# A change to a kernel

A Trainium2 kernel in raw Bass. Each change is traced through the code before it is run; then its result is given, and at the end why.

## The inputs

From the reference program:

~~~python
D_MODEL = 1024
BATCH = 1
SEQ = 256
DEPTH = 1
DEC_BATCH = 1
DEC_SEQ = 1024
PAST_LEN = 512
GRID_W = 64
HEAD_DIM = 64
ATTN_SCALE = HEAD_DIM ** -0.5
EPS = 1e-6
NA_HEADS = 8
NA_WIDTH = NA_HEADS * HEAD_DIM
NA_KH = 8
NA_KW = 16
NA_QCB = 16
NA_KCB = 32
NA_NCB = GRID_W // NA_QCB
WA_Q_HEADS = 8
WA_KV_HEADS = 2
WA_GROUP = WA_Q_HEADS // WA_KV_HEADS
WA_WIDTH = WA_Q_HEADS * HEAD_DIM
WA_KV_WIDTH = WA_KV_HEADS * HEAD_DIM
WINDOW = 128
WA_BLOCK = 128
ROPE_HALF = HEAD_DIM // 2
ROPE_BASE = 10000.0
IN_SPLITS = (NA_WIDTH, NA_WIDTH, NA_WIDTH, NA_WIDTH,
             WA_WIDTH, WA_KV_WIDTH, WA_KV_WIDTH, WA_WIDTH,
             D_MODEL, D_MODEL)
D_IN = 4 * NA_WIDTH + 2 * WA_WIDTH + 2 * WA_KV_WIDTH + 2 * D_MODEL
kernel_name = "hybrid_natten_swa_diffusion_step"
_drawn_inputs = setup_inputs
def setup_inputs(seed: int = 0) -> dict:
    key = jax.random.key(seed)
    ks = jax.random.split(key, 20)
    f32 = jnp.float32
    nrm = lambda k, shp, s: jax.random.normal(k, shp, f32) * s
    return {
        "x_prompt": nrm(ks[0], (BATCH, SEQ, D_MODEL), 1.0),
        "x_sample": nrm(ks[1], (DEC_BATCH, DEC_SEQ, D_MODEL), 1.0),
        "cache_a_k": nrm(ks[2], (DEC_BATCH, DEPTH, PAST_LEN, NA_HEADS, HEAD_DIM), 1.0),
        "cache_a_v": nrm(ks[3], (DEC_BATCH, DEPTH, PAST_LEN, NA_HEADS, HEAD_DIM), 1.0),
        "cache_b_k": nrm(ks[4], (DEC_BATCH, DEPTH, PAST_LEN, WA_KV_HEADS, HEAD_DIM), 1.0),
        "cache_b_v": nrm(ks[5], (DEC_BATCH, DEPTH, PAST_LEN, WA_KV_HEADS, HEAD_DIM), 1.0),
        "c": nrm(ks[6], (DEC_BATCH, D_MODEL), 1.0),
        "c_ctx": nrm(ks[7], (D_MODEL,), 1.0),
        "w_ada": nrm(ks[8], (DEPTH, D_MODEL, 3 * D_MODEL), D_MODEL ** -0.5),
        "b_ada": nrm(ks[9], (DEPTH, 3 * D_MODEL), 0.02),
        "w_in": nrm(ks[10], (DEPTH, D_MODEL, D_IN), D_MODEL ** -0.5),
        "rpb_a": nrm(ks[11], (DEPTH, NA_HEADS, 2 * NA_KH - 1, 2 * NA_KW - 1), 0.1),
        "sink_b": nrm(ks[12], (DEPTH, WA_Q_HEADS), 0.5),
        "w_br_a": nrm(ks[13], (DEPTH, NA_WIDTH, D_MODEL), NA_WIDTH ** -0.5),
        "w_br_b": nrm(ks[14], (DEPTH, WA_WIDTH, D_MODEL), WA_WIDTH ** -0.5),
        "w_out": nrm(ks[15], (DEPTH, D_MODEL, D_MODEL), D_MODEL ** -0.5),
        "final_norm_g": 1.0 + nrm(ks[16], (D_MODEL,), 0.02),
    }
def setup_inputs(seed=0):
    import zlib
    import numpy as np
    out = dict(_drawn_inputs(seed))
    spreads = {}
    factors = {'cache_a_k': 3.364,
     'cache_a_v': 3.015,
     'cache_b_k': 3.808,
     'cache_b_v': 3.406,
     'rpb_a': 64.0,
     'sink_b': 28.856,
     'final_norm_g': 8.197}
    for name, (base, spread) in spreads.items():
        noise = np.random.default_rng([zlib.crc32(name.encode()), seed]).standard_normal(out[name].shape)
        drawn = base * np.exp(spread * noise) if base else spread * noise
        out[name] = __import__('jax').numpy.asarray(drawn.astype(out[name].dtype))
    for name, factor in factors.items():
        out[name] = (out[name] * factor).astype(out[name].dtype)
    return out
~~~

## The kernel

This version passes the check below. Parts that the changes do not touch are left out, as marked.

~~~python
from contextlib import ExitStack
import numpy as np
import concourse.bass as bass
from concourse import mybir
F32 = mybir.dt.float32
F32R = mybir.dt.float32r
ALU = mybir.AluOpType
ACT = mybir.ActivationFunctionType
AX = mybir.AxisListType
P = 128
D = 1024
KD = D // P
LAT, PROMPT = 1024, 256
TOK = LAT + PROMPT
PAST = 512
HD = 64
# ... lines 17 to 28 left out
NB = KR * KC
# ... lines 30 to 34 left out
VH = 10
UNIT = 320
UNITS = TOK // UNIT
GROUPS = [(0, 512), (512, 512), (1024, 256)]
GATE_BLOCKS = 24
GPP = 3
STEPS = 10
CHUNKS = [1, 1] + [4] * 8
CHUNK0 = [sum(CHUNKS[:s]) for s in range(STEPS)]
NCHUNK = sum(CHUNKS)
def split_mm(eng, out, lhs, rhs, n_k):
    for k in range(n_k):
        for i, (a, b) in enumerate(((0, 0), (0, 1), (1, 0))):
            mm = eng.matmul(out, lhs(a, k), rhs(b, k), start=(k == 0 and i == 0), stop=(k == n_k - 1 and i == 2))
    return mm
def front(nc, io, block, left, right, right_later, ident, scol, hm, wv, wkb, wt, wraw, craw, w_in, w_hi, w_lo):
# ... lines 51 to 77 stand in the diff
        sem(n) for n in ("h_done", "hi_done", "lo_done", "wv_hi", "wv_lo", "wk_hi", "wk_lo"))
# ... lines 79 to 92 stand in the diff
        return XG[g][0] * P, XG[g][1] * P
    @block.sync
    def _(sp):
        def load_x(g):
# ... lines 97 to 167 stand in the diff
                for part in range(2):
                    for kv in range(2):
                        sp.dma_start(io["kb_d"][kv, part], kst[kv * HD:(kv + 1) * HD, part, :].bitcast(F32)
# ... lines 171 to 192 stand in the diff
            if i >= 2:
                pe.wait_ge(h_done, i - 1)
            for t in range(XG[g][1]):
                mm = pe.transpose(t_ps[:, i % 2, t * P:(t + 1) * P], x(g)[:, t, k * P:(k + 1) * P], ident[:, :])
            mm.then_inc(xt_done, 1)
        def keys_chunk(g, k):
            t0, n = tokens(g)
            pe.wait_ge(lo_done, g * KD + k + 1)
            for i, (a, b) in enumerate(((0, 0), (0, 1), (1, 0))):
                mm = pe.matmul(k_ps[:, 0:n], wkb[:, a, k * P:(k + 1) * P], hm[:, b, k, t0:t0 + n],
                               start=(k == 0 and i == 0), stop=(k == KD - 1 and i == 2))
# ... lines 204 to 239 stand in the diff
            value_unit(u)
        for j in range(4):
            transposed(KD + 2 * j)
            transposed(KD + 2 * j + 1)
            value_unit(3 + j)
        value_unit(7)
        pe.wait_ge(k_raw, 1)
        for k in range(KD):
            keys_chunk(1, k)
        for j in range(4):
            value_unit(8 + j)
            transposed(2 * KD + 2 * j)
# ... lines 252 to 264 stand in the diff
            n = XG[g][0] + t
            if t == 0:
                act.wait_ge(x_in[g], 16)
            if n > 0:
                act.wait_ge(sq_done, n)
            act.activation(junk[:, :], x(g)[:, t, :], ACT.Square, accum_out=ss[:, n:n + 1]).then_inc(sq_done, 1)
        def root(g):
            t0, n = XG[g]
# ... lines 273 to 278 stand in the diff
            act.wait_ge(xt_done, i + 1)
            if i >= 2:
                act.wait_ge(lo_done, i - 1)
            act.activation(h32[:, i % 2, 0:n], t_ps[:, i % 2, 0:n], ACT.Identity,
                           bias=modf[:, k, stream:stream + 1], scale=modf[:, KD + k, stream:stream + 1]
                           ).then_inc(h_done, 1)
# ... lines 285 to 307 stand in the diff
        act.wait_ge(eps_set, 1)
# ... lines 309 to 327 stand in the diff
        for j in range(4):
            modulate(KD + 2 * j)
            modulate(KD + 2 * j + 1)
            value(3 + j)
        for t in range(XG[2][1]):
            square(2, t)
        root(2)
# ... lines 335 to 343 left out
        for u in range(16, 2 * TT):
            value(u)
    @block.vector
    def _(dve):
        def normalise(g):
            t0, n = XG[g]
            dve.wait_ge(rms_done, g + 1)
            dve.reciprocal(rstd[:, t0:t0 + n], rms[:, t0:t0 + n]).then_inc(rstd_done, 1)
            dve.wait_ge(rstd_done, g + 1)
# ... lines 353 to 358 stand in the diff
            dve.wait_ge(h_done, i + 1)
            dve.tensor_copy(hm[:, 0, k, t0:t0 + n], h32[:, i % 2, 0:n]).then_inc(hi_done, 1)
            dve.wait_ge(hi_done, i + 1)
            dve.tensor_tensor(hm[:, 1, k, t0:t0 + n], h32[:, i % 2, 0:n], hm[:, 0, k, t0:t0 + n].bitcast(F32),
                              ALU.subtract).then_inc(lo_done, 1)
        def keys(g):
            t0, n = tokens(g)
            dve.wait_ge(k_raw, g + 1)
            if g < 2:
                dve.wait_ge(table_in, 32)
                dve.tensor_tensor(rot[:, :], raw[:, :], cos[:, t0:t0 + n], ALU.mult).then_inc(k_cos, 1)
                dve.stream_shuffle(swp[:, :], raw[:, :], SWAP16).then_inc(k_swp, 1)
                dve.wait_ge(k_swp, g + 1)
                dve.tensor_tensor(swp[:, :], swp[:, :], sin[:, t0:t0 + n], ALU.mult).then_inc(k_sin, 1)
                dve.wait_ge(k_sin, g + 1)
                dve.wait_ge(k_cos, g + 1)
                dve.tensor_tensor(rot[:, :], rot[:, :], swp[:, :], ALU.add).then_inc(k_rot, 1)
                dve.wait_ge(k_rot, g + 1)
            else:
                dve.tensor_copy(kout[:, :], rot[:, 0:n]).then_inc(k_copy, 1)
            dve.tensor_copy(kst[:, 0, t0:t0 + n], rot[:, 0:n]).then_inc(k_hi, 1)
            dve.wait_ge(k_hi, g + 1)
# ... lines 381 to 408 stand in the diff
            parts(KD + 2 * j)
            parts(KD + 2 * j + 1)
            value(3 + j)
        keys(0)
        normalise(2)
        value(7)
        keys(1)
        for j in range(4):
            value(8 + j)
            parts(2 * KD + 2 * j)
            parts(2 * KD + 2 * j + 1)
        for u in range(12, 16):
            value(u)
        keys(2)
# ... lines 423 to 429 stand in the diff
    A = branch == "a"
    with ExitStack() as ctx:
        def sb(name, shape, dt=F32):
            return ctx.enter_context(nc.sbuf_tensor(f"{name}_{branch}", shape, dt))
        def ps(name, shape):
            return ctx.enter_context(nc.psum_tensor(f"{name}_{branch}", shape, F32))
        def sem(name):
            return nc.alloc_semaphore(name=f"{name}_{branch}")
        q1 = sb("q1", [P, 2, TOK], F32R)
        q2 = sb("q2", [P, 2, TOK], F32R)
        kk = sb("kk", [P, 2, TOK], F32R)
# ... lines 441 to 447 left out
        ost = sb("ost", [P, TOK])
# ... lines 449 to 460 left out
        else:
            band = sb("band", [P, 3, NB])
            cos, sin = sb("cos", [P, LAT]), sb("sin", [P, LAT])
            raw, swp, rot = sb("raw", [P, 512]), sb("swp", [P, 512]), sb("rot", [P, 512])
# ... lines 465 to 470 left out
        t_ps = ps("t_ps", [P, 2, 512])
# ... lines 472 to 492 left out
        def tile(i, part, k):
            return wt[:, SLOT[i], part, k * P:(k + 1) * P]
# ... lines 495 to 510 left out
        g_out = [sem("g_out0"), sem("g_out1")]
# ... lines 512 to 542 left out
        def _(sp):
            with sp.Fori(0, PAIRS) as p:
# ... lines 545 to 566 left out
                else:
                    kv = p // 2
                    sp.wait_ge(exp_done, p * 2 * STEPS)
                    for h in range(2):
                        for part in range(2):
                            r0 = HD * ((h + part) % 2)
                            sp.dma_start(kk[r0:r0 + HD, h, :].bitcast(F32), io["kb_d"][kv, part]).then_inc(kk_in, 16)
# ... lines 574 to 586 left out
                else:
                    v = io["v_d"][:, bass.ds(kv * 128 + 1024, 128)]
                    sp.dma_start(vw[:, :, :].bitcast(F32), v[0:LAT, :].rearrange("(t p) n -> p t n", p=P)).then_inc(vw_in, 16)
                    sp.dma_start(vp[:, :, :].bitcast(F32), v[LAT:TOK, :].rearrange("(t p) n -> p t n", p=P)).then_inc(vw_in, 16)
# ... lines 591 to 604 left out
        def _(pool):
# ... lines 606 to 612 left out
            with pool.Fori(0, PAIRS) as p:
                def bias(h, ty):
                    n = 3 * h + ty
                    pool.wait_ge(comb_in[n % 2], (p * 3 + n // 2 + 1) * 16)
                    for t in range(2):
# ... lines 618 to 620 left out
                        pool.tensor_tensor(c, rm, c, ALU.subtract).then_inc(comb_t, 1)
                        pool.wait_ge(comb_t, p * 12 + 2 * n + t + 1)
                        pool.tensor_tensor(c, c, cm, ALU.add).then_inc(comb_done, 1)
# ... lines 624 to 627 left out
        def _(pe):
            pe.wait_ge(w_lo, BEFORE)
            with pe.Fori(0, PAIRS) as p:
                pe.wait_ge(exp_done, p * 2 * STEPS)
                def project(n):
# ... lines 633 to 639 left out
                    mm = split_mm(pe, s_ps[:, bank, 0:tn], lambda a, k: tile(i, a, k),
                                  lambda b, k: hm[:, b, k, t0:t0 + tn], KD)
                    mm.then_inc(proj_done, 1)
                def unit(u):
# ... lines 644 to 647 left out
                    mm = split_mm(pe, d_ps[:, 0:UNIT], lambda a, k: tile(i, a, k),
                                  lambda b, k: hm[:, b, k, t0:t0 + UNIT], KD)
                    mm.then_inc(d_done, 1)
# ... lines 651 to 659 left out
                def scores(s):
# ... lines 661 to 670 left out
                    for t in range(2):
                        if s < 2:
                            mm = score(s, t, s_ps[:, 2 * t, 0:PROMPT], lambda h, r: kk[r, h, LAT:TOK])
                            continue
                        score(s, t, s_ps[:, 2 * t + s % 2, :], lambda h, r: kc[r, h, :])
                        if A:
                            j = (s - 2) % 4
                            mm = score(s, t, near_bank(s, t),
                                       lambda h, r: grid(kk[r, h, :], 4 * t, KR, KC0[j], KC))
                        else:
                            w0 = min(max(s - 3, 0), 5) * P
                            mm = score(s, t, near_bank(s, t), lambda h, r: kk[r, h, w0:w0 + NB])
                    mm.then_inc(s_done, 1)
                def transposes(s, c):
# ... lines 685 to 689 left out
                    for b, (kb, t) in enumerate(chunk_blocks(s)[c]):
                        mm = pe.transpose(t_ps[:, n % 2, b * P:(b + 1) * P], probs_block(s, t, kb), ident[:, :])
                    mm.then_inc(t_done, 1)
                def weighted(s, half):
# ... lines 694 to 712 left out
                    for n, (v, b0, c0, nb) in enumerate(work):
                        for part in range(2):
                            mm = pe.matmul(o_ps[:, c0 * P:(c0 + nb) * P], v, pt[:, part, b0 * P:(b0 + nb) * P],
                                           start=(half == 0 and n == 0 and part == 0),
                                           stop=((half == 1 or s < 2) and n == len(work) - 1 and part == 1),
                                           skip_group_check=True)
                    mm.then_inc(pvb_done if half else pva_done, 1)
# ... lines 720 to 744 left out
        def _(act):
# ... lines 746 to 753 left out
            with act.Fori(0, PAIRS) as p:
                def split_caches():
# ... lines 756 to 760 left out
                    act.activation(vc[:, :, :, 0:HD],
                                   craw[:, PAST:PAST + 4 * CH * HD].rearrange("p (b h c) -> p b h c", h=CH, c=HD),
                                   ACT.Copy).then_inc(cvh, 1)
                def projected(n):
# ... lines 765 to 768 left out
                    if A and n < 3:
                        act.activation(tiled(q1[0:HD, 0, tok]), rows(bank[0:HD, :]), ACT.Copy).then_inc(xa, 1)
                        act.wait_ge(xd, p * 9 + 2 * n + 1)
                        act.activation(tiled(q1[0:HD, 1, tok]), rows(bank[HD:P, :]), ACT.Copy).then_inc(xa, 1)
# ... lines 773 to 814 left out
                def gate_out(u):
                    act.wait_ge(g_done, p * GPP * UNITS + u + 1)
                    blk = (p + base) * GPP + u // UNITS
# ... lines 818 to 888 left out
        def _(dve):
# ... lines 890 to 893 left out
            with dve.Fori(0, PAIRS) as p:
# ... lines 895 to 1030 left out
                def add_halves(s):
# ... lines 1032 to 1037 left out
                    elif A:
                        h, j = (s - 2) // 4, (s - 2) % 4
                        dst = grid(ost[HD * h:HD * h + HD, :], 0, ROWS, QC * j, QC)
                        dve.tensor_tensor(dst, o_ps[0:HD, 0:2 * P].rearrange("p (r c) -> p r c", c=QC),
                                          otmp[0:HD, :].rearrange("p (r c) -> p r c", c=QC), ALU.add).then_inc(o_done, 1)
# ... lines 1043 to 1070 left out
def finish(nc, io):
    with ExitStack() as ctx:
        def sb(name, shape, dt=F32):
            return ctx.enter_context(nc.sbuf_tensor(f"{name}_f", shape, dt))
        def sem(name):
            return nc.alloc_semaphore(name=f"{name}_f")
# ... lines 1077 to 1089 left out
        ss, rms, rstd = sb("ss", [P, 2]), sb("rms", [P, 2]), sb("rstd", [P, 2])
        epsc = sb("eps", [P, 1])
        b_ps = ctx.enter_context(nc.psum_tensor("b_ps", [P, 2, 2, 512], F32))
        y_ps = ctx.enter_context(nc.psum_tensor("y_ps", [P, 2, D], F32))
# ... lines 1094 to 1096 left out
        silu_done, og_prod, og_hi, og_lo = (sem(n) for n in ("silu", "og_prod", "og_hi", "og_lo"))
# ... lines 1098 to 1101 left out
        gate_in, gain_in, eps_set = sem("gate_in"), sem("gain_in"), sem("eps_set")
        y_mm, gated, res, sq_done, rms_done, r_done, y_done = (
            sem(n) for n in ("y_mm", "gated", "res", "sq", "rms", "r", "y"))
# ... lines 1105 to 1114 left out
        def wait_split(eng, m):
            if m in DVE_TILES:
                eng.wait_ge(w_lo_dve, DVE_TILES.index(m) + 1)
            else:
                eng.wait_ge(w_lo_pool, POOL_TILES.index(m) + 1)
# ... lines 1120 to 1125 left out
        def _(sp):
# ... lines 1127 to 1152 left out
            def body(i, first, last):
# ... lines 1154 to 1158 left out
                if first:
                    load_w(WT - 2)
                    load_w(WT - 1)
                    sp.dma_start(gain[:, :], io["gain"].to_broadcast([P, D])).then_inc(gain_in, 16)
# ... lines 1163 to 1189 left out
        def _(act):
            def silu(i, n):
                act.wait_ge(oz_in[n % 2], (i * (PIECES // 2) + n // 2 + 1) * 32)
                act.activation(oz[:, n % 2, 1, :, :], oz[:, n % 2, 1, :, :], ACT.Silu).then_inc(silu_done, 1)
            def high(m):
                act.wait_ge(w_in[m % 4], (m // 4 + 1) * 16)
                act.activation(parts(m)[0], raw_w(m), ACT.Copy).then_inc(w_hi, 1)
# ... lines 1197 to 1206 left out
            act.wait_ge(eps_set, 1)
            def body(i, first, last):
                sigmoid(i, 0)
                for j in range(KD):
# ... lines 1211 to 1216 left out
                    act.activation(mg[:, 0, j, :], tp[:, j % 2, 0, :], ACT.Copy).then_inc(mg_hi, 1)
# ... lines 1218 to 1223 left out
                for e in range(2):
                    act.wait_ge(res, i * 4 + 2 * e + 2)
                    act.activation(x[:, e, :], y[:, e, :], ACT.Square, accum_out=ss[:, e:e + 1]).then_inc(sq_done, 1)
# ... lines 1227 to 1233 left out
        def _(pool):
            def og_low(i, n):
                pool.wait_ge(og_hi, i * PIECES + n + 1)
                pool.tensor_tensor(og[:, 1, 2 * n:2 * n + 2, :], oz[:, n % 2, 0, :, :],
                                   og[:, 0, 2 * n:2 * n + 2, :].bitcast(F32), ALU.subtract).then_inc(og_lo, 1)
            def lows(j):
                for m in EXTRA[j]:
                    if m in POOL_TILES:
                        pool.wait_ge(w_hi, m + 1)
                        hi, lo = parts(m)
                        pool.tensor_tensor(lo, raw_w(m), hi.bitcast(F32), ALU.subtract).then_inc(w_lo_pool, 1)
            pool.memset(epsc[:, :], EPS).then_inc(eps_set, 1)
# ... lines 1246 to 1264 left out
        def _(pe):
            def body(i, first, last):
# ... lines 1267 to 1279 left out
                for e in range(2):
                    for n in range(2):
                        if not first:
                            pe.wait_ge(gated, i * 4 + 2 * e + n - 3)
                        for k in range(KD):
# ... lines 1285 to 1288 left out
                            for q, (a, b) in enumerate(((0, 0), (0, 1), (1, 0))):
                                mm = pe.matmul(y_ps[:, e, n * 512:(n + 1) * 512], mg[:, a, k, e * P:(e + 1) * P],
                                               wo[:, b, k, n * 512:(n + 1) * 512],
                                               start=(k == 0 and q == 0), stop=(k == KD - 1 and q == 2))
                        mm.then_inc(y_mm, 1)
            turns(pe, body)
        @block.vector
        def _(dve):
            def gate_o(i, n):
                dve.wait_ge(silu_done, i * PIECES + n + 1)
                dve.tensor_tensor(oz[:, n % 2, 0, :, :], oz[:, n % 2, 0, :, :], oz[:, n % 2, 1, :, :], ALU.mult
# ... lines 1300 to 1304 left out
            def low(m):
                dve.wait_ge(w_hi, m + 1)
                hi, lo = parts(m)
                dve.tensor_tensor(lo, raw_w(m), hi.bitcast(F32), ALU.subtract).then_inc(w_lo_dve, 1)
# ... lines 1309 to 1319 left out
            def body(i, first, last):
                for j in range(KD):
# ... lines 1322 to 1324 left out
                    for br in range(2):
                        dve.wait_ge(b_done[br], i * KD + j + 1)
                        dve.tensor_tensor(tp[:, j % 2, br, :], b_ps[:, j % 2, br, 0:CT], gt[:, j % GSLOTS, br, :], ALU.mult
# ... lines 1328 to 1338 left out
                for e in range(2):
# ... lines 1340 to 1342 left out
                    for n in range(2):
                        half = slice(n * 512, (n + 1) * 512)
                        dve.wait_ge(y_mm, i * 4 + 2 * e + n + 1)
                        dve.tensor_tensor(y[:, e, half], y_ps[:, e, half], gate[:, half], ALU.mult).then_inc(gated, 1)
                        dve.wait_ge(gated, i * 4 + 2 * e + n + 1)
                        dve.tensor_tensor(y[:, e, half], y[:, e, half], x[:, e, half], ALU.add).then_inc(res, 1)
                    dve.wait_ge(rms_done, i * 2 + e + 1)
                    dve.reciprocal(rstd[:, e:e + 1], rms[:, e:e + 1]).then_inc(r_done, 1)
                    dve.wait_ge(r_done, i * 2 + e + 1)
                    dve.scalar_tensor_tensor(out=y[:, e, :], in0=y[:, e, :], scalar=rstd[:, e:e + 1], in1=gain[:, :],
                                             op0=ALU.mult, op1=ALU.mult).then_inc(y_done, 1)
            turns(dve, body)
def build(nc, io):
    w_in, w_hi, w_lo = (nc.alloc_semaphore(name=n) for n in ("w_in", "w_hi", "w_lo"))
    before = nc.snapshot_sems()
    def sb(stack, name, shape, dt=F32, side="left"):
        return stack.enter_context(nc.sbuf_tensor(name, shape, dt, side=side))
    def ps(stack, name, shape):
        return stack.enter_context(nc.psum_tensor(name, shape, F32))
    with ExitStack() as ctx:
        hm = sb(ctx, "h", [P, 2, KD, TOK], F32R)
        ident = sb(ctx, "ident_sb", [P, P])
# ... lines 1365 to 1385 stand in the diff
            later["v_ps"] = ps(first, "v_ps", [P, 4, 512])
            block = first.enter_context(nc.Block())
            front(nc, io, block, left, right, later, ident, small["scol"], hm, wv, wkb, wt, wraw, craw, w_in, w_hi, w_lo)
        pairs(nc, io, hm, ident, wt, wraw, craw, w_in, w_hi, w_lo, "a")
        nc.clear_and_free_semaphores(nc.allocated_since(before))
        nc.all_engine_barrier()
        pairs(nc, io, hm, ident, wt, wraw, craw, w_in, w_hi, w_lo, "b")
    finish(nc, io)
def constants():
    c = {"ident": np.eye(P, dtype=np.float32)}
# ... lines 1396 to 1410 left out
    half = HD // 2
    inv = (np.float32(10000.0) ** (-np.arange(0, half, 2, dtype=np.float32) / np.float32(half))).astype(np.float32)
# ... lines 1413 to 1415 left out
    cos, sin = np.cos(ang).astype(np.float32), np.sin(ang).astype(np.float32)
    c["cos"] = np.tile(np.concatenate([cos, cos], 1).reshape(HD, LAT), (2, 1))
# ... lines 1418 to 1420 left out
def layout(x_prompt, x_sample, cache_a_k, cache_a_v, cache_b_k, cache_b_v, c, c_ctx, w_ada, b_ada, w_in, rpb_a,
# ... lines 1422 to 1426 left out
    a["b_col"] = f(b_ada)[0, :2 * D].reshape(2 * KD, P).T
    a["b_gate"] = f(b_ada)[:, 2 * D:]
    a["w_ada"] = f(w_ada)[0]
    blocks = f(w_in)[0].reshape(KD, P, -1, P).transpose(2, 1, 0, 3).reshape(-1, P, D)
    a["w_q"] = np.concatenate([blocks[0:4], blocks[16:20], np.zeros_like(blocks[0:1])])
    a["w_ka"], a["w_kb"] = np.concatenate([blocks[4:8], np.zeros_like(blocks[0:1])]), blocks[20]
    a["w_gate"] = np.concatenate([blocks[12:16], blocks[22:26], blocks[26:42], np.zeros_like(blocks[0:1])])
    cols = f(w_in)[0].reshape(KD, P, -1).transpose(1, 0, 2)
    a["w_v"] = np.concatenate([cols[:, :, 1024:1536], cols[:, :, 2688:2816]], -1)
    a["w_br"] = np.concatenate([f(w)[0].reshape(4, P, KD, P).transpose(2, 1, 0, 3) for w in (w_br_a, w_br_b)], 2
                               ).reshape(KD, P, D)
    a["w_out"] = f(w_out)[0].reshape(KD, P, D).transpose(1, 0, 2)
# ... lines 1439 to 1447 left out
    a["bias"] = np.stack([np.stack([win[:, :, r0:r0 + KR, off + 16:off + 16 + KC].reshape(NA_HEADS, P, NB)
# ... lines 1449 to 1452 left out
SCRATCH = {"v_d": [TOK, VH * 2 * HD], "kb_d": [2, 2, HD, TOK], "gates_d": [GATE_BLOCKS, P, TOK],
# ... lines 1454 to 1461 left out
    io = {}
# ... lines 1463 to 1465 left out
        io[name] = nc.dram_tensor(name, shape, F32, kind="Internal").ap()
    for name, shape in OUTS.items():
        io[name] = nc.dram_tensor(name, shape, F32, kind="ExternalOutput").ap()
# ... lines 1469 to 1475 left out
~~~

## The check

Each version is built for the chip and then run in the instruction-level simulator with its race detector on. The run must end, and the outputs must be finite and agree with the reference within bounds. A version can fail by a data race, a semaphore race, a deadlock, NaN or inf, wrong values, a read of memory that it has not written, or a refusal by the build. The simulator fills memory that was never written with NaN and refuses most reads of bytes that still belong to an earlier tile.

## Change 1, to the kernel above

~~~diff
--- before.py
+++ after.py
@@ -51,27 +51,32 @@
     def sem(name):
         return nc.alloc_semaphore(name=name)
     ccol, bcol, modf, ss, rms, rstd, epsc = left["ccol"], left["bcol"], left["modf"], left["ss"], left["rms"], left["rstd"], left["epsc"]
-    x1, x2, h32 = left["x1"], left["x2"], left["h32"]
-    wada, x0, vraw = right["wada"], right["x0"], right["vraw"]
+    x1, x2, h32, pick = left["x1"], left["x2"], left["h32"], left["pick"]
+    wada, x0 = right["wada"], right["x0"]
     cos, sin, raw, swp, rot = (right_later[n] for n in ("cos", "sin", "raw", "swp", "rot"))
     kst, vst, vout, kout, gw = (right_later[n] for n in ("kst", "vst", "vout", "kout", "gw"))
     mod_ps, t_ps, k_ps, v_ps = (right_later[n] for n in ("mod_ps", "t_ps", "k_ps", "v_ps"))
     junk = left["junk"]
-    kraw = h32[:, :, :].rearrange("p a b -> p (a b)")
+    modrow = h32[0:2, :, :]
+    gacc = x1[:, 2:4, :]
     grow = sin[0:2, :]
     XG = [(0, 4), (4, 4), (8, 2)]
     CHUNK = [(g, k) for g in range(3) for k in range(KD)]
     TT = TOK // P
     HW = VH * HD // 2
-    GATE_AT = 11
-    TILE_AT = [13, 15, 17]
+    VK = [(0, 3), (3, 3), (6, 2)]
+    UNITS_V = [(t, 0) for t in range(4)] + [(t, 1) for t in range(4)] + [(t, n) for t in range(4, TT) for n in range(2)]
+    TILE_AT = [13, 15, 18]
     TILE_SLOT = [2, 0, 1]
-    small_in, ident_in, kraw_in, eps_set, table_in = (
-        sem(n) for n in ("small_in", "ident_in", "kraw_in", "eps_set", "table_in"))
+    GATE_AT = 9
+    RING = 8
+    SHIFT, KEYS, VALUES0, SCALE, VALUES1 = 0, 8, 9, 12, 20
+    small_in, ident_in, eps_set, pick_set, table_in = (
+        sem(n) for n in ("small_in", "ident_in", "eps_set", "pick_set", "table_in"))
     x_in = [sem(f"x_in{g}") for g in range(3)]
-    ada_in = [sem(f"ada_in{i}") for i in range(8)]
-    vraw_in = [sem(f"vraw_in{i}") for i in range(2)]
-    silu_done, ada_used, mod_ready = (sem(n) for n in ("silu_done", "ada_used", "mod_ready"))
+    ring_in = [sem(f"ring_in{i}") for i in range(RING)]
+    silu_done, ada_used, mod_row, mod_col, mod_ready = (
+        sem(n) for n in ("silu_done", "ada_used", "mod_row", "mod_col", "mod_ready"))
     sq_done, rms_done, rstd_done, xn_done, xt_done = (
         sem(n) for n in ("sq_done", "rms_done", "rstd_done", "xn_done", "xt_done"))
     h_done, hi_done, lo_done, wv_hi, wv_lo, wk_hi, wk_lo = (
@@ -79,14 +84,22 @@
     k_mm, k_raw, k_swp, k_cos, k_sin, k_rot, k_hi, k_lo, k_copy, k_out = (
         sem(n) for n in ("k_mm", "k_raw", "k_swp", "k_cos", "k_sin", "k_rot", "k_hi", "k_lo", "k_copy", "k_out"))
     mm_done, v_hi, v_lo, v_copy, vo_out = (sem(n) for n in ("v_mm", "v_hi", "v_lo", "v_copy", "vo_out"))
-    v_out = [sem(f"v_out{i}") for i in range(2)]
+    v_out = [sem(f"v_out{i}") for i in range(4)]
     wg_in = [sem(f"wg_in{i}") for i in range(2)]
-    gb_in, wg_used, g_row, g_out = sem("gb_in"), sem("wg_used"), sem("g_row"), sem("g_out")
+    gb_in, g_acc, g_mm, g_row, g_out = (sem(n) for n in ("gb_in", "g_acc", "g_mm", "g_row", "g_out"))
     def x(g):
         return (x0, x1, x2)[g]
-    def ada(i):
-        s = i % 8
+    def ring(n):
+        s = n % RING
         return wada[:, s, :] if s < 6 else x2[:, s - 6, :]
+    def ring_wait(eng, n):
+        eng.wait_ge(ring_in[n % RING], 16 * (n // RING + 1))
+    def values_raw(n):
+        k0, nk = VK[n % 3]
+        return ring(VALUES0 + n if n < 3 else VALUES1 + n - 3)[:, 0:nk * HW].rearrange("p (k c) -> p k c", c=HW)
+    def values_split(n, part):
+        k0, nk = VK[n % 3]
+        return wv[:, part, k0:k0 + nk, (n // 3) * HW:(n // 3 + 1) * HW]
     def wgate(kg):
         return (gw, craw)[kg % 2]
     def tokens(g):
@@ -97,71 +110,93 @@
             t0, n = XG[g]
             sp.dma_start(x(g)[:, :, :], io["x"][t0 * P:(t0 + n) * P, :].rearrange("(t p) d -> p t d", p=P)
                          ).then_inc(x_in[g], 16)
-        def load_ada(i):
-            if i >= 8:
-                sp.wait_ge(ada_used, i - 7)
-            k, half = i // 2, i % 2
-            sp.dma_start(ada(i), io["w_ada"][k * P:(k + 1) * P, half * D:(half + 1) * D]).then_inc(ada_in[i % 8], 16)
-        def load_v(k):
-            if k >= 2:
-                sp.wait_ge(wv_lo, k - 1)
-            sp.dma_start(vraw[:, k % 2, :], io["w_v"][:, k, :]).then_inc(vraw_in[k % 2], 16)
+        def load_ada(half, k):
+            n = (SHIFT, SCALE)[half] + k
+            if n >= SCALE and n - RING < KEYS:
+                sp.wait_ge(ada_used, n - RING + 1)
+            elif n >= SCALE and n - RING == KEYS:
+                sp.wait_ge(wk_lo, 1)
+            elif n >= SCALE:
+                sp.wait_ge(wv_lo, n - RING - VALUES0 + 1)
+            sp.dma_start(ring(n), io["w_ada"][k * P:(k + 1) * P, half * D:(half + 1) * D]).then_inc(ring_in[n % RING], 16)
+        def load_keys():
+            sp.wait_ge(ada_used, KEYS - RING + 1)
+            sp.dma_start(ring(KEYS), io["w_kb"]).then_inc(ring_in[KEYS % RING], 16)
+        def load_v(m):
+            n = VALUES0 + m if m < 3 else VALUES1 + m - 3
+            used = n - RING if n < SCALE else KD + n - RING - SCALE
+            sp.wait_ge(ada_used, used + 1)
+            k0, nk = VK[m % 3]
+            sp.dma_start(values_raw(m), io["w_v"][:, k0:k0 + nk, (m // 3) * HW:(m // 3 + 1) * HW]
+                         ).then_inc(ring_in[n % RING], 16)
         def load_gate(kg):
             if kg >= 2:
-                sp.wait_ge(wg_used, kg - 1)
+                sp.wait_ge(g_acc, 2 * (kg - 1))
             sp.dma_start(wgate(kg)[:, :], io["w_ada"][kg * P:(kg + 1) * P, 2 * D:3 * D]).then_inc(wg_in[kg % 2], 16)
         def load_tile(n):
             src = (io["w_gate"][0], io["w_q"][0], io["w_ka"][0])[n]
             if n > 0:
                 sp.wait_ge(w_lo, n)
             sp.dma_start(wraw[:, :], src).then_inc(w_in, 16)
-        def store_v(t):
-            sp.wait_ge(v_lo, 2 * t + 2)
-            sp.dma_start(io["v_d"][t * P:(t + 1) * P, :], vst[:, t % 2, :, :].rearrange("p h c -> p (h c)").bitcast(F32)
-                         ).then_inc(v_out[t % 2], 16)
+        def store_v(u):
+            t, n = UNITS_V[u]
+            if t >= 8:
+                e = t - 8
+                sp.wait_ge(v_copy, 2 * e + n + 1)
+                if n == 0:
+                    sp.dma_start(io["new_av"][e * P:(e + 1) * P, 0:HW], vout[:, e, 0:HW]).then_inc(vo_out, 16)
+                else:
+                    sp.dma_start(io["new_av"][e * P:(e + 1) * P, HW:], vout[:, e, HW:8 * HD]).then_inc(vo_out, 16)
+                    sp.dma_start(io["new_bv"][e * P:(e + 1) * P, :], vout[:, e, 8 * HD:]).then_inc(vo_out, 16)
+            sp.wait_ge(v_lo, u + 1)
+            sp.dma_start(io["v_d"][t * P:(t + 1) * P, n * 2 * HW:(n + 1) * 2 * HW],
+                         vst[:, u % 4, :, :].rearrange("p h c -> p (h c)").bitcast(F32)).then_inc(v_out[u % 4], 16)
         sp.dma_start(ccol[:, :, :], io["c_col"]).then_inc(small_in, 16)
         sp.dma_start(bcol[:, :], io["b_col"]).then_inc(small_in, 16)
-        load_ada(0)
-        load_ada(1)
+        for k in range(4):
+            load_ada(0, k)
+        sp.dma_start(ident[:, :], io["ident"]).then_inc(ident_in, 16)
         load_x(0)
-        sp.dma_start(ident[:, :], io["ident"]).then_inc(ident_in, 16)
-        sp.dma_start(kraw, io["w_kb"]).then_inc(kraw_in, 16)
-        for k in range(1, KD):
-            load_ada(2 * k)
-            load_ada(2 * k + 1)
-            load_v(k - 1)
-        load_v(KD - 1)
+        for k in range(4, KD):
+            load_ada(0, k)
+        load_keys()
+        for m in range(3):
+            load_v(m)
+        for k in range(KD):
+            load_ada(1, k)
         load_x(1)
+        for m in range(3, 6):
+            load_v(m)
         sp.wait_ge(ada_used, 2 * KD)
-        load_x(2)
         sp.dma_start(cos[:, :], io["cos"]).then_inc(table_in, 16)
         sp.dma_start(sin[:, :], io["sin"]).then_inc(table_in, 16)
-        sp.wait_ge(wv_lo, KD)
+        sp.wait_ge(wv_lo, 6)
+        load_x(2)
+        sp.wait_ge(xn_done, XG[1][0])
         load_gate(0)
         load_gate(1)
-        for t in range(6):
-            store_v(t)
+        for u in range(GATE_AT + 2):
+            store_v(u)
         sp.wait_ge(k_sin, 2)
         sp.dma_start(grow, io["b_gate"].to_broadcast([2, D])).then_inc(gb_in, 16)
+        load_gate(2)
         sp.wait_ge(lo_done, len(CHUNK))
         load_tile(0)
-        load_gate(2)
         load_gate(3)
-        store_v(6)
+        store_v(11)
         load_gate(4)
+        store_v(12)
+        load_gate(5)
+        store_v(13)
         load_tile(1)
-        load_gate(5)
-        store_v(7)
         load_gate(6)
+        store_v(14)
+        load_gate(7)
+        store_v(15)
         load_tile(2)
-        load_gate(7)
-        for t in range(8, TT):
-            e = t - 8
-            sp.wait_ge(v_copy, 2 * e + 2)
-            sp.dma_start(io["new_av"][e * P:(e + 1) * P, :], vout[:, e, 0:8 * HD]).then_inc(vo_out, 16)
-            sp.dma_start(io["new_bv"][e * P:(e + 1) * P, :], vout[:, e, 8 * HD:]).then_inc(vo_out, 16)
-            store_v(t)
-            if t == 8:
+        for u in range(16, 2 * TT):
+            store_v(u)
+            if u == 17:
                 sp.wait_ge(k_copy, 1)
                 sp.dma_start(io["new_bk"], kout[:, :]).then_inc(k_out, 16)
                 sp.wait_ge(k_lo, 3)
@@ -171,22 +206,35 @@
                                      ).then_inc(k_out, 16)
         sp.wait_ge(g_row, 1)
         sp.dma_start(io["gate_d"], grow).then_inc(g_out, 16)
-        sp.wait_ge(v_out[0], 16 * TT // 2)
-        sp.wait_ge(v_out[1], 16 * TT // 2)
-        sp.wait_ge(vo_out, 64)
+        for i in range(4):
+            sp.wait_ge(v_out[i], 16 * 2 * TT // 4)
+        sp.wait_ge(vo_out, 96)
         sp.wait_ge(k_out, 80)
         sp.wait_ge(g_out, 16)
     @block.gpsimd
     def _(pool):
         pool.memset(epsc[:, :], EPS).then_inc(eps_set, 1)
-        pool.wait_ge(wk_hi, 1)
-        pool.tensor_tensor(wkb[:, 1, :], kraw, wkb[:, 0, :].bitcast(F32), ALU.subtract).then_inc(wk_lo, 1)
-        for k in range(KD):
-            pool.wait_ge(wv_hi, k + 1)
-            pool.tensor_tensor(wv[:, 1, k, :], vraw[:, k % 2, :], wv[:, 0, k, :].bitcast(F32), ALU.subtract
-                               ).then_inc(wv_lo, 1)
+        pool.memset(pick[:, :], 0.0).then_inc(pick_set, 1)
+        pool.wait_ge(pick_set, 1)
+        pool.memset(pick[:, 0:1], 1.0).then_inc(pick_set, 1)
+        pool.memset(pick[:, 3:4], 1.0).then_inc(pick_set, 1)
     @block.tensor
     def _(pe):
+        def modulation(half, k):
+            ring_wait(pe, (SHIFT, SCALE)[half] + k)
+            for c in range(2):
+                mm = pe.matmul(v_ps[0:2, 2 * half + c, :], scol[:, k, :],
+                               ring((SHIFT, SCALE)[half] + k)[:, c * 512:(c + 1) * 512],
+                               start=(k == 0), stop=(k == KD - 1))
+            mm.then_inc(ada_used, 1)
+        def columns(half):
+            for b in range(KD):
+                if b % 4 == 0:
+                    pe.wait_ge(mod_row, 2 * half + b // 4 + 1)
+                blk = half * KD + b
+                mm = pe.transpose(mod_ps[:, 2 * blk:2 * blk + 2], modrow[:, b // 4, (b % 4) * P:(b % 4 + 1) * P],
+                                  ident[0:2, 0:2])
+            mm.then_inc(mod_col, 1)
         def transposed(i):
             g, k = CHUNK[i]
             pe.wait_ge(xn_done, XG[g][0] + XG[g][1])
@@ -204,36 +252,41 @@
             if k == KD - 1:
                 mm.then_inc(k_mm, 1)
         def value_unit(u):
-            t, n = u // 2, u % 2
+            t, n = UNITS_V[u]
             if u == 0:
-                pe.wait_ge(wv_lo, KD)
+                pe.wait_ge(wv_lo, 3)
+            if u == 4:
+                pe.wait_ge(wv_lo, 6)
             pe.wait_ge(lo_done, KD * (1 if t < 4 else 2 if t < 8 else 3))
             if u >= 4:
                 pe.wait_ge(v_lo, u - 3)
             split_mm(pe, v_ps[:, u % 4, 0:HW], lambda a, k: hm[:, a, k, t * P:(t + 1) * P],
                      lambda b, k: wv[:, b, k, n * HW:(n + 1) * HW], KD).then_inc(mm_done, 1)
-        def gate_chunk(kg):
-            pe.wait_ge(wg_in[kg % 2], 16 * (kg // 2 + 1))
-            if kg == 0:
-                pe.wait_ge(h_done, len(CHUNK))
+        def gate_sum():
+            pe.wait_ge(g_acc, 2 * KD)
+            pe.wait_ge(pick_set, 3)
+            pe.wait_ge(h_done, len(CHUNK))
             for c in range(2):
-                mm = pe.matmul(t_ps[0:2, c, :], scol[:, kg, :], wgate(kg)[:, c * 512:(c + 1) * 512],
-                               start=(kg == 0), stop=(kg == KD - 1))
-            mm.then_inc(wg_used, 1)
+                for s in range(2):
+                    mm = pe.matmul(t_ps[0:2, c, :], pick[:, 2 * s:2 * s + 2], gacc[:, s, c * 512:(c + 1) * 512],
+                                   start=(s == 0), stop=(s == 1))
+            mm.then_inc(g_mm, 1)
         pe.wait_ge(silu_done, 1)
-        for i in range(2 * KD):
-            k, half = i // 2, i % 2
-            pe.wait_ge(ada_in[i % 8], 16 * (i // 8 + 1))
-            for b in range(KD):
-                blk = half * KD + b
-                mm = pe.matmul(mod_ps[:, 2 * blk:2 * blk + 2], ada(i)[:, b * P:(b + 1) * P], scol[:, k, :],
-                               start=(i == 0 and b == 0), stop=(k == KD - 1), skip_group_check=True)
-            mm.then_inc(ada_used, 1)
+        for k in range(KD):
+            modulation(0, k)
         pe.wait_ge(ident_in, 16)
+        for k in range(4):
+            modulation(1, k)
+        columns(0)
+        for k in range(4, KD - 1):
+            modulation(1, k)
+        transposed(0)
+        transposed(1)
+        modulation(1, KD - 1)
+        columns(1)
         pe.wait_ge(wk_lo, 1)
-        transposed(0)
         for k in range(KD):
-            if k + 1 < KD:
+            if 1 <= k < KD - 1:
                 transposed(k + 1)
             keys_chunk(0, k)
         for u in range(3):
@@ -252,13 +305,14 @@
             transposed(2 * KD + 2 * j + 1)
         for u in range(12, 16):
             value_unit(u)
-            gate_chunk(u - 12)
         pe.wait_ge(k_raw, 2)
         for k in range(KD):
             keys_chunk(2, k)
-        for u in range(16, 2 * TT):
-            value_unit(u)
-            gate_chunk(u - 12)
+        value_unit(16)
+        value_unit(17)
+        gate_sum()
+        value_unit(18)
+        value_unit(19)
     @block.scalar
     def _(act):
         def square(g, t):
@@ -273,6 +327,9 @@
             act.wait_ge(sq_done, t0 + n)
             act.activation(rms[:, t0:t0 + n], ss[:, t0:t0 + n], ACT.Sqrt, bias=epsc[:, 0:1], scale=1.0 / D
                            ).then_inc(rms_done, 1)
+        def values_high(m):
+            ring_wait(act, VALUES0 + m if m < 3 else VALUES1 + m - 3)
+            act.activation(values_split(m, 0), values_raw(m), ACT.Copy).then_inc(wv_hi, 1)
         def modulate(i):
             g, k = CHUNK[i]
             n, stream = XG[g][1] * P, int(g == 2)
@@ -285,23 +342,27 @@
         def keys(g):
             n = tokens(g)[1]
             act.wait_ge(k_mm, g + 1)
+            if g == 0:
+                act.wait_ge(ada_used, 2 * KD)
             if g == 1:
                 act.wait_ge(k_swp, 1)
             if g == 2:
                 act.wait_ge(k_lo, 2)
             act.activation((rot if g == 2 else raw)[:, 0:n], k_ps[:, 0:n], ACT.Copy).then_inc(k_raw, 1)
         def value(u):
-            t, n = u // 2, u % 2
+            t, n = UNITS_V[u]
             act.wait_ge(mm_done, u + 1)
-            if n == 0 and t >= 2:
-                act.wait_ge(v_out[t % 2], (t // 2) * 16)
+            if u >= 4:
+                act.wait_ge(v_out[u % 4], (u // 4) * 16)
             if t >= 8:
                 act.activation(vout[:, t - 8, n * HW:(n + 1) * HW], v_ps[:, u % 4, 0:HW], ACT.Copy).then_inc(v_copy, 1)
-            act.activation(vst[:, t % 2, 5 * n:5 * n + 5, 0:HD],
-                           v_ps[:, u % 4, 0:HW].rearrange("p (h c) -> p h c", c=HD), ACT.Copy).then_inc(v_hi, 1)
+            act.activation(vst[:, u % 4, :, 0:HD], v_ps[:, u % 4, 0:HW].rearrange("p (h c) -> p h c", c=HD), ACT.Copy
+                           ).then_inc(v_hi, 1)
             if u in TILE_AT:
                 i = TILE_AT.index(u)
                 act.wait_ge(w_in, 16 * (i + 1))
+                if i == 2:
+                    act.wait_ge(g_mm, 1)
                 act.activation(wt[:, TILE_SLOT[i], 0, :], wraw[:, :], ACT.Copy).then_inc(w_hi, 1)
         act.wait_ge(small_in, 32)
         act.activation(scol[:, :, :], ccol[:, :, :], ACT.Silu).then_inc(silu_done, 1)
@@ -309,19 +370,21 @@
         for t in range(XG[0][1]):
             square(0, t)
         root(0)
-        act.wait_ge(kraw_in, 16)
-        act.activation(wkb[:, 0, :], kraw, ACT.Copy).then_inc(wk_hi, 1)
-        for k in range(KD):
-            act.wait_ge(vraw_in[k % 2], 16 * (k // 2 + 1))
-            act.activation(wv[:, 0, k, :], vraw[:, k % 2, :], ACT.Copy).then_inc(wv_hi, 1)
-        act.wait_ge(wk_lo, 1)
+        ring_wait(act, KEYS)
+        act.activation(wkb[:, 0, :], ring(KEYS), ACT.Copy).then_inc(wk_hi, 1)
+        for m in range(3):
+            values_high(m)
+        act.wait_ge(ada_used, 2 * KD)
+        act.wait_ge(mod_col, 1)
+        act.activation(modrow[:, 0, :], v_ps[0:2, 2, :], ACT.Copy).then_inc(mod_row, 1)
         act.wait_ge(mod_ready, 2)
         for i in range(KD):
             modulate(i)
         for t in range(XG[1][1]):
             square(1, t)
         root(1)
-        act.wait_ge(table_in, 32)
+        for m in range(3, 6):
+            values_high(m)
         keys(0)
         for u in range(3):
             value(u)
@@ -353,6 +416,10 @@
             for t in range(n):
                 dve.tensor_scalar(x(g)[:, t, :], x(g)[:, t, :], rstd[:, t0 + t:t0 + t + 1], None, ALU.mult
                                   ).then_inc(xn_done, 1)
+        def values_low(m):
+            dve.wait_ge(wv_hi, m + 1)
+            dve.tensor_tensor(values_split(m, 1), values_raw(m), values_split(m, 0).bitcast(F32), ALU.subtract
+                              ).then_inc(wv_lo, 1)
         def parts(i):
             g, k = CHUNK[i]
             t0, n = tokens(g)
@@ -381,28 +448,53 @@
             dve.tensor_tensor(kst[:, 1, t0:t0 + n], rot[:, 0:n], kst[:, 0, t0:t0 + n].bitcast(F32), ALU.subtract
                               ).then_inc(k_lo, 1)
         def value(u):
-            t, n = u // 2, u % 2
             dve.wait_ge(v_hi, u + 1)
-            dve.tensor_tensor(vst[:, t % 2, 5 * n:5 * n + 5, HD:], v_ps[:, u % 4, 0:HW].rearrange("p (h c) -> p h c", c=HD),
-                              vst[:, t % 2, 5 * n:5 * n + 5, 0:HD].bitcast(F32), ALU.subtract).then_inc(v_lo, 1)
+            dve.tensor_tensor(vst[:, u % 4, :, HD:], v_ps[:, u % 4, 0:HW].rearrange("p (h c) -> p h c", c=HD),
+                              vst[:, u % 4, :, 0:HD].bitcast(F32), ALU.subtract).then_inc(v_lo, 1)
             if u in TILE_AT:
                 i = TILE_AT.index(u)
                 dve.wait_ge(w_hi, i + 1)
                 dve.tensor_tensor(wt[:, TILE_SLOT[i], 1, :], wraw[:, :], wt[:, TILE_SLOT[i], 0, :].bitcast(F32),
                                   ALU.subtract).then_inc(w_lo, 1)
+            if GATE_AT <= u < GATE_AT + KD:
+                gate_product(u - GATE_AT)
+        def gate_product(kg):
+            dve.wait_ge(wg_in[kg % 2], 16 * (kg // 2 + 1))
+            for s in range(2):
+                if kg == 0:
+                    dve.wait_ge(xt_done, 2 * KD)
+                    dve.tensor_scalar(gacc[:, s, :], wgate(kg)[:, :], scol[:, kg, s:s + 1], None, ALU.mult
+                                      ).then_inc(g_acc, 1)
+                else:
+                    dve.wait_ge(g_acc, 2 * (kg - 1) + s + 1)
+                    dve.scalar_tensor_tensor(out=gacc[:, s, :], in0=wgate(kg)[:, :], scalar=scol[:, kg, s:s + 1],
+                                             in1=gacc[:, s, :], op0=ALU.mult, op1=ALU.add).then_inc(g_acc, 1)
+        mods = mod_ps[:, 0:4 * KD].rearrange("p (b s) -> p b s", s=2)
+        bias = bcol[:, :].rearrange("p (b o) -> p b o", o=1)
         normalise(0)
         dve.wait_ge(small_in, 32)
-        dve.wait_ge(ada_used, 2 * KD)
-        mods = mod_ps[:, 0:4 * KD].rearrange("p (b s) -> p b s", s=2)
-        bias = bcol[:, :].rearrange("p (b o) -> p b o", o=1)
+        dve.wait_ge(ada_used, KD)
+        for c in range(2):
+            dve.tensor_copy(modrow[:, c, :], v_ps[0:2, c, :]).then_inc(mod_row, 1)
+        dve.wait_ge(wk_hi, 1)
+        dve.tensor_tensor(wkb[:, 1, :], ring(KEYS), wkb[:, 0, :].bitcast(F32), ALU.subtract).then_inc(wk_lo, 1)
+        for m in range(3):
+            values_low(m)
+        dve.wait_ge(mod_col, 1)
         dve.tensor_tensor(modf[:, 0:KD, :], mods[:, 0:KD, :], bias[:, 0:KD, :].to_broadcast([P, KD, 2]), ALU.add
                           ).then_inc(mod_ready, 1)
+        dve.wait_ge(ada_used, 2 * KD)
+        dve.wait_ge(mod_row, 3)
+        dve.tensor_copy(modrow[:, 1, :], v_ps[0:2, 3, :]).then_inc(mod_row, 1)
+        dve.wait_ge(mod_col, 2)
         dve.scalar_tensor_tensor(out=modf[:, KD:, :], in0=mods[:, KD:, :], scalar=1.0,
                                  in1=bias[:, KD:, :].to_broadcast([P, KD, 2]), op0=ALU.add, op1=ALU.add
                                  ).then_inc(mod_ready, 1)
         for i in range(KD):
             parts(i)
         normalise(1)
+        for m in range(3, 6):
+            values_low(m)
         for u in range(3):
             value(u)
         for j in range(4):
@@ -423,7 +515,7 @@
         for u in range(16, 2 * TT):
             value(u)
         dve.wait_ge(gb_in, 16)
-        dve.wait_ge(wg_used, KD)
+        dve.wait_ge(g_mm, 1)
         dve.tensor_tensor(grow, t_ps[0:2, :, :].rearrange("p a b -> p (a b)"), grow, ALU.add).then_inc(g_row, 1)
 SWAP16 = [(i + 16) % 32 for i in range(32)]
 def pairs(nc, io, hm, ident, wt, wraw, craw, w_in, w_hi, w_lo, branch):
@@ -1365,21 +1457,20 @@
         with ExitStack() as first:
             small = {n: sb(first, n, shape, side="right") for n, shape in (
                 ("ccol", [P, KD, 2]), ("scol", [P, KD, 2]), ("bcol", [P, 2 * KD]), ("modf", [P, 2 * KD, 2]),
-                ("ss", [P, 12]), ("rms", [P, 12]), ("rstd", [P, 12]), ("epsc", [P, 1]))}
+                ("ss", [P, 12]), ("rms", [P, 12]), ("rstd", [P, 12]), ("epsc", [P, 1]), ("pick", [P, 4]))}
             small["junk"] = sb(first, "junk", [P, D], mybir.dt.bfloat16, "right")
             wv = sb(first, "wv", [P, 2, KD, VH * HD], F32R, "right")
             wkb = sb(first, "wkb", [P, 2, D], F32R, "right")
             with ExitStack() as begin:
                 left = dict(small, x1=sb(begin, "x1", [P, 4, D]), x2=sb(begin, "x2", [P, 2, D]),
                             h32=sb(begin, "h32", [P, 2, 512]))
-                right = dict(wada=sb(begin, "wada", [P, 6, D], side="right"), x0=sb(begin, "x0", [P, 4, D], side="right"),
-                             vraw=sb(begin, "vraw", [P, 2, VH * HD], side="right"))
+                right = dict(wada=sb(begin, "wada", [P, 6, D], side="right"), x0=sb(begin, "x0", [P, 4, D], side="right"))
             wt = sb(ctx, "wt", [P, 3, 2, D], F32R)
             wraw = sb(ctx, "wraw", [P, D])
             craw = sb(ctx, "craw", [P, D])
             later = {n: sb(first, n, shape, dt, "right") for n, shape, dt in (
                 ("cos", [P, LAT], F32), ("sin", [P, LAT], F32), ("raw", [P, 512], F32), ("swp", [P, 512], F32),
-                ("rot", [P, 512], F32), ("kst", [P, 2, TOK], F32R), ("vst", [P, 2, VH, 2 * HD], F32R),
+                ("rot", [P, 512], F32), ("kst", [P, 2, TOK], F32R), ("vst", [P, 4, VH // 2, 2 * HD], F32R),
                 ("vout", [P, 2, VH * HD], F32), ("kout", [P, PROMPT], F32), ("gw", [P, D], F32))}
             for n, shape in (("mod_ps", [P, 512]), ("t_ps", [P, 2, 512]), ("k_ps", [P, 512])):
                 later[n] = ps(first, n, shape)
~~~

### Trace

1. The diff in order.
- Names: `kraw` and `vraw` go; `modrow = h32[0:2]`, `gacc = x1[:, 2:4]`, an 8-slot ring (`wada` 0-5, `x2` 6-7), `VK`, `UNITS_V`, `pick`, new semaphores, four `v_out`.
- SP: `load_ada`, `load_keys`, `load_v` share the ring; `cos`/`sin`, `load_x(2)`, the gate loads and half-tile stores move.
- Pool: subtractions leave, `pick` memsets enter.
- PE: modulation goes to `v_ps` rows and is transposed into `mod_ps`; `gate_sum` replaces `gate_chunk`.
- ACT and DVE: weight splits in six pieces, `modrow` copies, gate products, later tile waits.
- Allocation: `vraw` leaves, `pick` enters, `vst` becomes `[P, 4, 5, 128]`.

2. Ring numbering: shift is n=0..7 (slots 0-7), keys n=8 (slot 0), values m=0..2 n=9..11 (slots 1-3), scale n=12..19 (slots 4,5,6,7,0,1,2,3), values m=3..5 n=20..22 (slots 4,5,6). Does each reload wait for its previous occupant?
- n=12 waits `ada_used` 5 and n=15 waits 8: shift 4 and 7 consumed.
- n=16 waits `wk_lo` 1; n=17..19 wait `wv_lo` 1..3.
- `load_keys` waits 1; `load_v(0..2)` wait 2, 3, 4.
- `load_v(3)`: `used = 8+20-8-12 = 8`, wait 9; m=4 and 5 wait 10 and 11.
Ring on ring is guarded, and slot 4's waits of 16, 32, 48 match n=4, 12, 20.

3. Can the early phase stall? n=16 needs `wk_lo`, which DVE gives after `ada_used` 8 and before it waits on `mod_col`. ACT produces `wk_hi` and `wv_hi` 1..3 before its `ada_used` 16 wait. PE runs scale 0..3, then `columns(0)` on `mod_row` 1 and 2, then scale 4..6 from loads that DVE's lows release. `transposed(0)` and `transposed(1)` need only `xn_done` 4, given by `normalise(0)`. No cycle appears.

4. `mod_row` has two writers. DVE makes 1 and 2, ACT makes 3 after `mod_col` 1 (itself after `mod_row` 2), and DVE waits for 3 before making 4. No wait can be met by a different increment.

5. Operands: `matmul(v_ps[0:2, bank, :], scol[:, k, :], ring[...512])` is K=128, M=2, N=512, one bank. The transpose of `modrow` [2,128] with `ident[0:2, 0:2]` gives [128,2]. `pick` columns (1,0) and (0,1) steer the sums of `gacc` stream 0 and 1 to rows 0 and 1; both memsets of ones follow the zero memset's wait, and PE waits `pick_set` 3. These are sound.

6. Later schedule. `gate_product(kg)` runs at u=9..16. `load_gate(2)` waits `g_acc` 2 (u=9), `load_gate(7)` waits 12 (u=14); `gate_sum` follows unit 17 and waits 16. ACT at u=18 waits `g_mm` before writing `wt` slot 1, which lies on `x1[:, 2:4]`. Stores: 20 units over four semaphores give 80 each, matching `16 * 2 * TT // 4`; `vo_out` is 6*16 = 96. Value 15 needs store 11, issued after `load_gate(3)` on `g_acc` 4 from u=10. All advance.

7. Which bytes do the later right-hand tensors take? The `begin` stack closes before `later` is allocated, so these reuse `wada` and `x0`. `wada` is 24 KiB and `x0` 16 KiB. Later: `cos` 4, `sin` 4, `raw` 2, `swp` 2, `rot` 2, `kst` 10 (24 KiB in all), `vst` 10, `vout` 5, `kout` 1 (16 KiB), then `gw` 4 in fresh space. With T the lower edge of `wkb`, a right-hand stack growing down puts `wada` at [T-24K, T), so slot 5 is [T-4K, T) and slot 4 is [T-8K, T-4K). `cos`, allocated first, is [T-4K, T): slot 5. `sin` is slot 4.

8. Is `cos` loaded only after slot 5 is finished with? Its last occupant is n=21, `values_raw(4)`; slot 4's is n=20, `values_raw(3)`. SP runs:
`for m in range(3, 6): load_v(m)`, `sp.wait_ge(ada_used, 2 * KD)`, then `sp.dma_start(cos[:, :], io["cos"])` and `sin`, and only then `sp.wait_ge(wv_lo, 6)`.
`ada_used` 16 means that PE has consumed scale 7. It says nothing about values m=3 and 4. Their readers come later: ACT runs `values_high(3..5)` after eight `modulate` calls, the squares and `root(1)`; DVE runs `values_low(3..5)` after `parts(0..7)` and `normalise(1)`. `modulate(0)` itself needs `mod_ready` 2, which needs `ada_used` 16.

9. Does another edge order them? ACT's `ring_wait` for n=20 and 21 covers the arrival of the values, not the table DMAs. Nothing makes the table DMAs wait for `wv_hi` or `wv_lo` 4 and 5. The load of n=21 and the `cos` load are also two DMA writes to the same bytes with no completion wait between them; the Trainium skill's DMA page says that DMAs from one queue are not ordered and that only the completion semaphore orders them. On any likely schedule the tables land before ACT reads, so the second half of `wv`, chunks 0-5, would be split from cosines and sines. In the removed code `vraw` was a separate buffer, so `ada_used` 16 closed all of `wada`; the ring makes that wait insufficient.

10. Does the finding depend on stack direction? Growing upward, `cos` and `sin` would take slots 0 and 1, whose last occupants n=16 and 17 are covered by `ada_used` 16. The allocator is not printed; a right side growing down from the end is the plain reading of `side="right"`.

11. A second place, independent of that: `mod_ps` is one bank. After `mod_col` 1, DVE reads `mods[:, 0:KD, :]` and gives `mod_ready` 1. PE's `columns(1)` starts transposing into the same bank on `mod_row` 3, which ACT gives after `ada_used` 16 and `mod_col` 1. Neither implies `mod_ready` 1. PE's last scale load follows `wv_lo` 3, which comes before DVE's add, not after it. The columns differ (0-15 against 16-23), but the Trainium skill's PSUM page has a TensorE write against a VectorE read of one bank and quadrant collide whichever addresses they touch. Timing probably separates the two; no semaphore does.

12. Weighing: the `cos`/`sin` loads over unread value weights are unordered on every schedule, and the same DMAs also conflict with the value loads. The `mod_ps` bank pair is a possible second and falls in the same class. Wrong values would follow, but the race detector should report the unordered accesses first. The forecast is a data race.

Verdict before the run: it fails with a data race (chance of passing: 13 in 100).

### Result

The version failed with a data race.

~~~text
RaceCondition: Single-core race (core 0)
WRITE(cos) without proper synchronization with prior op WRITE(wada) that updates ring_in5 to 48, but this WRITE only waited on ring_in5 >= 32. Both are SDMA packets (numbered per (queue, engine) ring, over the whole run, in the order their producers registered them): prior is packets on HWDGE queue of SP (qSPDynamicHW) engines 0,1,2,3,4,5,6,7,8,9,10,11,12,13,14,15 (#26 on engine 0); current is packets on HWDGE queue of SP (qSPDynamicHW) engines 0,1,2,3,4,5,6,7,8,9,10,11,12,13,14,15 (#28 on engine 0): same ring (engine 0), but no packet from #26 up to (not including) #28 carries DMB or WB, and  [cut]
Prior Instruction I-92 :  SP DMACopy wait:S[ada_used]>=10 out=[dt.float32@wada_set+5120:[[6144, 128], [320, 3], [1, 320]]] in=[dt.float32@in_w_v_set+2240:[[5120, 128], [640, 3], [1, 320]]] queue=qSPDynamicHW mode=Copy oob_is_err=True cce_op=AluOpType.bypass single_packet=False ant_dge_precooked=True  update:S[ring_in5]+=16
Current Instruction I-96 :  SP DMACopy wait:S[ada_used]>=16 out=[dt.float32@cos_set:[[1024, 128], [1, 1024]]] in=[dt.float32@in_cos_set:[[1024, 128], [1, 1024]]] queue=qSPDynamicHW mode=Copy oob_is_err=True cce_op=AluOpType.bypass single_packet=False ant_dge_precooked=True  update:S[table_in]+=16
~~~

## Trying a fix

Steps 7 to 9 found this: the prior write is `load_v(4)`, n=21, raising `ring_in5` to 48; the current one is the `cos` load, knowing only 32 through `ada_used` 16. The tables must wait for `wv_lo` 6. Step 11's `mod_ps` overlap needs `mod_ready` 1. The message is cut.

~~~diff
--- before.py
+++ after.py
@@ -169,7 +169,7 @@
             load_v(m)
         sp.wait_ge(ada_used, 2 * KD)
+        sp.wait_ge(wv_lo, 6)
         sp.dma_start(cos[:, :], io["cos"]).then_inc(table_in, 16)
         sp.dma_start(sin[:, :], io["sin"]).then_inc(table_in, 16)
-        sp.wait_ge(wv_lo, 6)
         load_x(2)
         sp.wait_ge(xn_done, XG[1][0])
@@ -229,4 +229,6 @@
             mm.then_inc(ada_used, 1)
         def columns(half):
+            if half == 1:
+                pe.wait_ge(mod_ready, 1)
             for b in range(KD):
                 if b % 4 == 0:
~~~

`wv_lo` 6 follows both readers of values 3 to 5, and through `wv_hi` the arrival of `ring_in5` 48, so both table loads are ordered. DVE gives it before `keys(0)` waits for `table_in`, and gives `mod_ready` 1 before it waits for `ada_used` 16, so neither wait closes a cycle. No count or space changes. The remaining risk is a second race among the many reused buffers, or wrong values, hidden behind the first fault; the recount of the printed waits found none. Chance of passing: 82 in 100.

The patched version passed the check.

The run confirms that the patched program has no reported race and no deadlock. The wait on `wv_lo` 6, moved ahead of the table loads, orders the reported pair; the wait on `mod_ready` 1 is the only one added. On a chip the patched version was not run. The patch cures the fault. `wv_lo` 6 asks for one piece more than the tables need: 5 would cover `cos` and 4 `sin`. What it gives up is the overlap of the table loads with the last weight splits. The `mod_ready` wait guards a pair that no run reported, and no run tested it alone.

## Why change 1 failed

The deciding rule is in the Trainium skill's DMA page: a later DMA's write is not ordered after an earlier DMA's write merely because both are on one queue; the page's remedy is that the issuing engine waits, here through other waits, for the earlier one's full completion count. Before the change `wada` held only `w_ada` pieces, so `ada_used` 16 stood for the last use of every slot.

A chip could be harmed: ACT reads those slots only after eight `modulate` calls, so tables can replace unread weights (not run).

The trace in hindsight. The forecast was right. Steps 7 to 9 decided it and hold. The message confirms the write-write half of step 9; the overwrite of unread values was not run.

Step 10 rested on an unprinted allocator; the message shows `cos` conflicting with slot 5, so the right side does grow down. The second fault, step 11, is real in the printed code: `columns(1)` waits for `mod_row` 3 while DVE may still read `mod_ps`. No run reported it. The patched version does not have it: `columns` there begins with `pe.wait_ge(mod_ready, 1)` for half 1.

To carry over. When a change puts a new kind of data into a ring, find the last occupant of every slot and check that any later tensor on those bytes waits for that occupant's last reader, not for the old occupants' counter.
